# A change to a kernel

A Trainium2 kernel in raw Bass. Each change is traced through the code before it is run; then its result is given, and at the end why.

## The inputs

From the reference program:

~~~python
D_MODEL = 1024
BATCH = 1
SEQ = 512
DEPTH = 1
DEC_BATCH = 8
DEC_SEQ = 16
PAST_LEN = 256
CHUNK = 64
EPS = 1e-6
ROPE_BASE = 10000.0
RET_HEADS = 8
RET_DK = 64
RET_DV = 64
MLA_HEADS = 8
MLA_NOPE = 64
MLA_ROPE = 32
MLA_V = 64
MLA_Q_RANK = 256
MLA_KV_RANK = 256
Q_BLOCK = 128
RET_QK_W = RET_HEADS * RET_DK
RET_V_W = RET_HEADS * RET_DV
MLA_OUT_W = MLA_HEADS * MLA_V
MIX_W = RET_V_W + MLA_OUT_W
IN_COLS = 2 * RET_QK_W + 2 * RET_V_W + MLA_Q_RANK + MLA_KV_RANK + MLA_ROPE
PEER_HEADS = 8
PEER_N_KEYS = 128
PEER_N_EXPERTS = PEER_N_KEYS * PEER_N_KEYS
PEER_DK = 256
PEER_TOPK = 16
PEER_BLOCK = 256
kernel_name = 'hybrid_retention_mla_peer_stream'
_drawn_inputs = setup_inputs
def setup_inputs(seed: int = 0) -> dict:
    key = jax.random.key(seed)
    ks = jax.random.split(key, 20)
    f32 = jnp.float32
    def nrm(k, shape, scale):
        return jax.random.normal(k, shape, f32) * scale
    def gain(k, shape):
        return 1.0 + 0.02 * jax.random.normal(k, shape, f32)
    return {
        'x_prompt': nrm(ks[0], (BATCH, SEQ, D_MODEL), 1.0),
        'x_sample': nrm(ks[1], (DEC_BATCH, DEC_SEQ, D_MODEL), 1.0),
        'cache_mla_ckv': nrm(ks[2], (DEPTH, DEC_BATCH, PAST_LEN, MLA_KV_RANK), 1.0),
        'cache_mla_krope': nrm(ks[3], (DEPTH, DEC_BATCH, PAST_LEN, MLA_ROPE), 1.0),
        'state_retention': nrm(ks[4], (DEPTH, DEC_BATCH, RET_HEADS, RET_DK, RET_DV), 0.5),
        'ln1_w': gain(ks[5], (DEPTH, D_MODEL)),
        'w_in': nrm(ks[6], (DEPTH, D_MODEL, IN_COLS), D_MODEL ** -0.5),
        'ret_gn_w': gain(ks[7], (DEPTH, RET_V_W)),
        'mla_q_norm_w': gain(ks[8], (DEPTH, MLA_Q_RANK)),
        'mla_w_uq': nrm(ks[9], (DEPTH, MLA_Q_RANK, MLA_HEADS, MLA_NOPE + MLA_ROPE), MLA_Q_RANK ** -0.5),
        'mla_kv_norm_w': gain(ks[10], (DEPTH, MLA_KV_RANK)),
        'mla_w_uk': nrm(ks[11], (DEPTH, MLA_KV_RANK, MLA_HEADS, MLA_NOPE), MLA_KV_RANK ** -0.5),
        'mla_w_uv': nrm(ks[12], (DEPTH, MLA_KV_RANK, MLA_HEADS, MLA_V), MLA_KV_RANK ** -0.5),
        'w_o': nrm(ks[13], (DEPTH, MIX_W, D_MODEL), MIX_W ** -0.5),
        'ln2_w': gain(ks[14], (DEPTH, D_MODEL)),
        'peer_w_q': nrm(ks[15], (DEPTH, D_MODEL, PEER_HEADS * PEER_DK), D_MODEL ** -0.5),
        'peer_sub_keys': nrm(ks[16], (DEPTH, PEER_HEADS, 2, PEER_N_KEYS, PEER_DK // 2), (PEER_DK // 2) ** -0.5),
        'peer_u': nrm(ks[17], (DEPTH, PEER_N_EXPERTS, D_MODEL), D_MODEL ** -0.5),
        'peer_v': nrm(ks[18], (DEPTH, PEER_N_EXPERTS, D_MODEL), PEER_HEADS ** -0.5),
        'lnf_w': gain(ks[19], (D_MODEL,)),
    }
def setup_inputs(seed=0):
    import zlib
    import numpy as np
    out = dict(_drawn_inputs(seed))
    spreads = {}
    factors = {'ret_gn_w': 13.089,
     'mla_q_norm_w': 7.588,
     'mla_kv_norm_w': 2.736,
     'lnf_w': 22.76,
     'ln2_w': 13.378}
    for name, (base, spread) in spreads.items():
        noise = np.random.default_rng([zlib.crc32(name.encode()), seed]).standard_normal(out[name].shape)
        drawn = base * np.exp(spread * noise) if base else spread * noise
        out[name] = jnp.asarray(drawn.astype(out[name].dtype))
    for name, factor in factors.items():
        out[name] = (out[name] * factor).astype(out[name].dtype)
    return out
~~~

## The kernel

This version passes the check below. Parts that the changes do not touch are left out, as marked.

~~~python
from contextlib import ExitStack
import numpy as np
import concourse.bass as bass
from concourse import mybir
F32 = mybir.dt.float32
U32 = mybir.dt.uint32
ALU = mybir.AluOpType
ACT = mybir.ActivationFunctionType
AX_X = mybir.AxisListType.X
P = 128
D_MODEL = 1024
SEQ = 512
DEC_BATCH = 8
# ... lines 14 to 17 left out
HEADS = 8
HD = 64
ROPE = 32
RANK = 256
QD = HD + ROPE
IN_COLS = 4 * HEADS * HD + 2 * RANK + ROPE
PROMPT_TILES = SEQ // P
TILES = PROMPT_TILES + 1
SAMPLE = PROMPT_TILES
KD = D_MODEL // P
KEYS = 128
TOPK = 16
EXPERTS = KEYS * KEYS
HP = 2 * HEADS
# ... lines 32 to 39 stand in the diff
U_SLOTS = 7
V_SLOTS = 8
LAG = 16
SCALE = float(QD) ** -0.5
OFF_Q, OFF_K, OFF_V, OFF_G = 0, 512, 1024, 1536
OFF_CQ, OFF_CKV, OFF_KPE = 2048, 2304, 2560
# ... lines 46 to 87 stand in the diff
    return [after - before for before, after in zip(upto, upto[1:])]
def unit_span(t, step):
    before = (0, *ENDS)[t] + sum(slot_units(t)[:step])
# ... lines 91 to 103 stand in the diff
    return t - 1 if at == 0 and 1 <= t <= TILES else None
def rows_at(number):
    return range(DOTS * (number - V_AFTER), DOTS * (number - V_AFTER) + DOTS) if number >= V_AFTER else ()
# ... lines 107 to 120 left out
    same = (i[:, None] // DEC_SEQ) == (i[None, :] // DEC_SEQ)
# ... lines 122 to 137 left out
def build(nc, a, out):
    g_sample = [float(np.exp(v * DEC_SEQ)) for v in log_decay()]
    ctx = ExitStack()
    with ctx:
        def sb(name, shape, dt=F32):
            return ctx.enter_context(nc.sbuf_tensor(name, shape, dt))
        def sem(name):
# ... lines 145 to 157 stand in the diff
        cos64 = sb("cos64", [P, TILES, HD // 2])
        sin64 = sb("sin64", [P, TILES, HD // 2])
        cos32 = sb("cos32", [P, TILES, ROPE // 2])
# ... lines 161 to 168 left out
        ident = sb("ident", [P, P])
        ln1 = sb("ln1", [P, KD])
        ln2 = sb("ln2", [P, D_MODEL])
# ... lines 172 to 178 left out
        krt = keys_all[0:ROPE, 2048:2560]
# ... lines 180 to 192 stand in the diff
        def wv(lo, n, parts=P, dt=None):
            return work[0:parts, lo:lo + n]
        def three(ap, k):
            return ap.rearrange("p (k n) -> p k n", k=k)
# ... lines 197 to 204 left out
        urow = [rows[:, i, :] for i in range(U_SLOTS)]
        vrow = [rows[:, U_SLOTS + i, :] for i in range(V_SLOTS)]
# ... lines 207 to 221 left out
        cq_t = three(wv(R + 512, 256), 2)
        ckvt_s = three(wv(R + 768, 256), 2)
        krt_s = wv(R + 1024, 128, ROPE)
        qpe = wv(R + 1152, 256)
        ptmp = wv(R + 1408, 256)
# ... lines 227 to 233 stand in the diff
        prob_t = [wv(R + 5824 + 512 * i, 512) for i in range(2)]
# ... lines 235 to 243 left out
        PART = HEADS // PARTS
# ... lines 245 to 248 left out
        ti = three(wv(MIX + 256, 256).bitcast(U32), HP)
        tif = three(wv(MIX + 512, 256), HP)
# ... lines 251 to 261 stand in the diff
            return F[i][0:parts, :].rearrange("p (k n) -> p k n", k=8)
# ... lines 263 to 275 left out
        xt_ok, mm_in, ev_in = sem("xt_ok"), sem("mm_in"), sem("ev_in")
        xt_pair_ok, ev_pj = sem("xt_pair_ok"), sem("ev_pj")
# ... lines 278 to 280 left out
        mm_ss, ev_ss, mm_su, ev_su, vm_ok = sem("mm_ss"), sem("ev_ss"), sem("mm_su"), sem("ev_su"), sem("vm_ok")
# ... lines 282 to 286 left out
        mm_qn, ev_qn, tr_pe, ev_pe, mm_ql, ev_ql = (sem("mm_qn"), sem("ev_qn"), sem("tr_pe"), sem("ev_pe"),
                                                    sem("mm_ql"), sem("ev_ql"))
# ... lines 289 to 293 left out
        ms_2, root_2, x2_ok, tr_x2, ev_x2 = sem("ms_2"), sem("root_2"), sem("x2_ok"), sem("tr_x2"), sem("ev_x2")
        ev_pq, mm_ps, ev_ps = sem("ev_pq"), sem("mm_ps"), sem("ev_ps")
        bd_ok, be_ok, picks_ok = sem("bd_ok"), sem("be_ok"), sem("picks_ok")
# ... lines 297 to 309 stand in the diff
        def pieces(t):
# ... lines 311 to 313 left out
        def _(sp):
# ... lines 315 to 318 left out
            for dst, name in ((cos64, "cos64"), (sin64, "sin64"), (dmask, "d_prompt")):
                sp.dma_start(dst[:, :, :], a[name]).then_inc(consts_in[0], 16)
            for dst, name in ((k_prompt, "k_prompt"), (ident, "ident")):
                sp.dma_start(dst[:, :], a[name]).then_inc(consts_in[0], 16)
# ... lines 323 to 341 left out
            for t in range(TILES):
# ... lines 343 to 398 left out
                if t in PAIRED:
                    for b in range(IN_BLOCKS):
                        n = block_base(t) + KD + HP + b
                        sp.wait_ge(wblk_used, n - WB + 1)
                        if b < IN_BLOCKS - 1:
                            dst, src = wblk[:, n % WB, :], a["w_in"][b // 4, :, D_MODEL * (b % 4):D_MODEL * (b % 4 + 1)]
                        else:
                            dst, src = wblk[:, n % WB, 0:KD * ROPE], a["w_in_pe"]
# ... lines 407 to 414 left out
            sp.wait_ge(y_out, 16 * TILES)
            sp.wait_ge(outs_done, 16 * (1 + SAMPLE + TILES))
# ... lines 417 to 419 left out
        def _(pool):
            for cb, buf in loads:
                if cb in (3, 4):
# ... lines 423 to 429 stand in the diff
                t, pick = divmod(n, PICKS)
                if n % PART_PICKS == 0:
                    pool.wait_ge(picks_ok, n // PART_PICKS + 1)
                if n >= U_SLOTS:
                    pool.wait_ge(dot_ok, n - U_SLOTS + 1)
                nc.gpsimd.indirect_dma_start(urow[n % U_SLOTS], None, a["u"],
                                             bass.IndirectOffsetOnAxis(eidx[:, t % 2, pick:pick + 1], 0)
# ... lines 437 to 454 stand in the diff
            def project_first(cb, buf):
                pe.wait_ge(win_in[buf], 16 * (1 + (cb in (3, 4))))
                pe.wait_ge(xt_ok, KD)
                if cb >= 4:
                    pe.wait_ge(ev_in, cb - 3)
# ... lines 460 to 466 left out
            def project(t, b):
# ... lines 468 to 471 left out
                if b % 4 == 0:
                    if cb < 2:
                        pe.wait_ge(ev_ps, 4 * t + 3 + cb)
                    else:
                        pe.wait_ge(ev_pj, 12 * p + 2 * (cb - 1))
# ... lines 477 to 482 left out
                                  start=(k == 0), stop=(k == KD - 1), skip_group_check=True)
# ... lines 484 to 491 stand in the diff
                    dst = f4(g, HD)
# ... lines 493 to 495 left out
            def ret_scores(t):
# ... lines 497 to 502 left out
            def ret_sums(t):
# ... lines 504 to 531 left out
            w4 = w_uq[:, :, :].rearrange("p k (h d) -> p k h d", h=HEADS)
            def turn_c(t):
# ... lines 534 to 541 left out
                tr(F[3][0:ROPE, 0:P], kpe, ident[:, :]).then_inc(tr_c, 1)
            def q_rope(t):
                pe.wait_ge(ev_c, t + 1)
                for k in range(2):
# ... lines 546 to 559 stand in the diff
                    for g, bank in ((0, 3), (1, 0)):
                        for i in range(4):
# ... lines 562 to 575 stand in the diff
                n = t * HEADS + u
                if u == 0:
                    pe.wait_ge(ev_ql, 4 * (t + 1))
# ... lines 579 to 581 left out
                dst = F[u % 2]
# ... lines 583 to 636 left out
            def w_o(t, i):
# ... lines 638 to 646 left out
            def turn_x2(t):
                pe.wait_ge(x2_ok, t + 1)
# ... lines 649 to 663 stand in the diff
                    n = block_base(t) + KD + hp
# ... lines 665 to 669 left out
            def key_scores(t, g):
# ... lines 671 to 675 left out
                for i in range(4):
# ... lines 677 to 699 stand in the diff
                else:
                    pe.wait_ge(ev_in, NIN)
# ... lines 702 to 704 left out
                last.then_inc(sum_ok, 1)
# ... lines 706 to 722 stand in the diff
                for number in unit_span(t, step):
                    unit(number)
            for t in range(TILES):
                for number, (step, i, _) in enumerate(steps_of(t)):
# ... lines 727 to 757 left out
                    elif step == "query":
                        if i < HEADS:
                            query(t, i)
                        if i >= 2 and i % 2 == 0:
# ... lines 762 to 775 stand in the diff
            copy = nc.scalar.copy
# ... lines 777 to 796 left out
            def project(t, cb):
# ... lines 798 to 801 left out
                nc.scalar.activation(pj[:, 512 * cb:512 * cb + w], F[2 * (cb % 2)][:, 0:w], ACT.Copy,
                                     scale=rstd1[:, t + 1:t + 2]).then_inc(ev_pj, 1)
                if 3 * p + cb // 2 > 0:
                    act.wait_ge(stored[cb % 2], 16 * (3 * p + cb // 2))
                nc.scalar.activation(stage[:, cb % 2, 0:w], F[2 * (cb % 2) + 1][:, 0:w], ACT.Copy,
                                     scale=rstd1[:, t + 2:t + 3]).then_inc(ev_pj, 1)
                act.wait_ge(ev_pj, 12 * p + 2 * cb + 2)
                act.dma_start(proj_d[p, :, 512 * cb:512 * cb + w], stage[:, cb % 2, 0:w]
                              ).then_inc(stored[cb % 2], 16)
            def turn_qk(t):
# ... lines 812 to 814 left out
                for g in range(4):
                    act.wait_ge(tr_qk, 4 * t + g + 1)
                    dst = (q_t, q_t, k_t, k_t)[g][:, 4 * (g % 2):4 * (g % 2) + 4, :]
                    copy(dst, f4(g, HD)).then_inc(ev_qk, 1)
                nc.scalar.activation(sgm, pj[:, OFF_G:OFF_G + 512], ACT.Exp, scale=-1.0).then_inc(eg_ok, 1)
            def spread_copy(t, dst, g, src):
                if t < SAMPLE:
                    return copy(dst[:, 4 * g:4 * g + 4, :], src)
                by_seq = dst.rearrange("p b (h s) -> p b h s", h=HEADS)[:, :, 4 * g:4 * g + 4, :]
                return copy(by_seq, src.rearrange("p h (b s) -> p b h s", b=DEC_BATCH))
            def turn_c(t):
                act.wait_ge(tr_c, t + 1)
                copy(cq_t, f4(2)[:, 0:2, :])
                kt, rt = (ckvt[:, :, P * t:P * t + P], krt[:, P * t:P * t + P]) if t < SAMPLE else (ckvt_s, krt_s)
# ... lines 829 to 837 stand in the diff
                        act.wait_ge(tr_pe, 2 * t + g + 1)
                        spread_copy(t, qpe_t, g, f4(bank, ROPE)).then_inc(ev_pe, 1)
                for g in range(2):
                    bank = ((1, 2), (3, 0))[k][g]
                    act.wait_ge(mm_ql, 4 * t + 2 * k + g + 1)
                    spread_copy(t, qlat[:, k, :, :], g, f4(bank)).then_inc(ev_ql, 1)
            def exps(t, u):
                n = t * HEADS + u
                nk = nkeys(t)
                act.wait_ge(nm_ok, n + 1)
                if u >= 2:
                    act.wait_ge(tr_p, n - 1)
                nc.scalar.activation(prob[u % 2][:, 0:nk], F[u % 2][:, 0:nk], ACT.Exp, scale=SCALE,
                                     bias=stat[:, 24 + u % 2:25 + u % 2],
                                     accum_out=stat[:, 26 + u % 2:27 + u % 2]).then_inc(exp_ok, 1)
# ... lines 853 to 862 left out
            def copy_values(t, u):
                act.wait_ge(mm_pv, t * HEADS + u + 1)
                src = F[3][:, 0:256].rearrange("p (k n) -> p k n", k=2)
# ... lines 866 to 872 left out
            def values_up(t):
                act.wait_ge(mm_mo, t + 1)
                copy(mix[:, 512:1024], F[0][:, :]).then_inc(ev_mo, 1)
            def turn_mix(t):
                for g in range(2):
                    act.wait_ge(tr_mix, 2 * t + g + 1)
                    copy(mix_t[:, 4 * g:4 * g + 4, :], f4(1 + g)).then_inc(ev_mix, 1)
            def turn_x2(t):
                for g in range(2):
                    act.wait_ge(tr_x2, 2 * t + g + 1)
                    copy(x2_t[:, 4 * g:4 * g + 4, :], f4(1 + g)).then_inc(ev_x2, 1)
            def copy_queries(t, g):
# ... lines 885 to 887 left out
                copy(pq_t[:, 4 * g:4 * g + 4, :], f4(3 if g % 2 == 0 else 0)).then_inc(ev_pq, 1)
            def copy_key_scores(t, g):
                act.wait_ge(mm_ps, 4 * t + g + 1)
                copy(sc[:, 4 * g:4 * g + 4, :], f4(1 + g % 2)).then_inc(ev_ps, 1)
# ... lines 892 to 915 stand in the diff
                if t >= 1:
                    act.wait_ge(y_out, 16 * t)
                nc.scalar.activation(ybuf[:, :], acc[:, :], ACT.Square, accum_out=stat[:, 36:37]).then_inc(sq_f, 1)
# ... lines 919 to 926 stand in the diff
                for number in unit_span(t, step):
                    unit(number)
            for t in range(TILES):
                for number, (step, i, _) in enumerate(steps_of(t)):
                    if step == "turn_qk":
                        turn_qk(t)
                    elif step == "silu":
                        act.wait_ge(ms_gn, t + 1)
                        nc.scalar.activation(stat[:, 8:16], stat[:, 0:8], ACT.Sqrt).then_inc(root_gn, 1)
                    elif step == "latents":
                        act.wait_ge(ms_c, t + 1)
                        nc.scalar.activation(stat[:, 18:20], stat[:, 16:18], ACT.Sqrt).then_inc(root_c, 1)
# ... lines 939 to 955 left out
                    elif step == "norm2":
                        act.wait_ge(ms_2, t + 1)
                        nc.scalar.activation(stat[:, 31:32], stat[:, 30:31], ACT.Sqrt).then_inc(root_2, 1)
                    elif step == "turn_x2":
                        turn_x2(t)
                    elif step == "query":
# ... lines 962 to 964 left out
                            copy_queries(t, i // 2)
# ... lines 966 to 985 stand in the diff
            v = nc.vector
            steps = [0]
            def link(ins):
                steps[0] += 1
                ins.then_inc(dve_step, 1)
                dve.wait_ge(dve_step, steps[0])
            def row(ap, n):
                return ap.unsqueeze(2).to_broadcast([ap.shape[0], ap.shape[1], n])
            def mid(ap, n):
                return ap.unsqueeze(1).to_broadcast([ap.shape[0], n, ap.shape[1]])
            def rotate(dst, src, tmp, cos, sin, heads, half):
# ... lines 997 to 1107 left out
            def maxima(t, u):
# ... lines 1109 to 1116 left out
                v.tensor_scalar(stat[:, 24 + u % 2:25 + u % 2], stat[:, 20 + u % 2:21 + u % 2], -SCALE, None,
                                ALU.mult).then_inc(nm_ok, 1)
            def normalise(t, u):
# ... lines 1120 to 1123 left out
                v.tensor_scalar(prob[u % 2][:, 0:nk], prob[u % 2][:, 0:nk], stat[:, 28 + u % 2:29 + u % 2], None,
                                ALU.mult).then_inc(p_ok, 1)
            def residual(t):
                h = hbuf[:, t % 2, :]
                dve.wait_ge(wblk_used, block_base(t) + KD)
# ... lines 1129 to 1135 stand in the diff
                if t == 0:
# ... lines 1137 to 1143 stand in the diff
                    last = v.max(vals[:, i, 0:8], values_of(i))
# ... lines 1145 to 1161 left out
            def pairs(part):
                heads = slice(PART * part, PART * part + PART)
# ... lines 1164 to 1166 left out
            def places(t, part):
                heads = slice(PART * part, PART * part + PART)
# ... lines 1169 to 1175 left out
            def look_up(part, c):
                heads = slice(PART * part, PART * part + PART)
                link(v.tensor_tensor(hot3, row(sm[4 + c], TOPK), mid(count16[:, :], PART_PICKS), ALU.is_equal))
                link(v.tensor_tensor(hot, hot, tif4[:, heads, c, :].unsqueeze(2).to_broadcast(wide), ALU.mult))
                link(v.tensor_reduce(sm[6 + c], hot3, AX_X, ALU.add))
# ... lines 1181 to 1187 stand in the diff
                v.tensor_tensor(three(gate[:, t % 2, cols], PART), three(sm[1], PART), row(stat[:, 48:48 + PART], TOPK),
                                ALU.mult).then_inc(picks_ok, 1)
            def key_top16(t, g):
                dve.wait_ge(ev_ps, 4 * t + g + 1)
# ... lines 1192 to 1223 stand in the diff
                v.tensor_scalar(stat[:, 37:38], stat[:, 36:37], 1.0 / D_MODEL, EPS, ALU.mult, ALU.add
                                ).then_inc(ms_f, 1)
                dve.wait_ge(root_f, t + 1)
                link(v.reciprocal(stat[:, 39:40], stat[:, 38:39]))
# ... lines 1228 to 1236 stand in the diff
                    finish(finish_at(number))
# ... lines 1238 to 1240 left out
            for t in range(TILES):
                for number, (step, i, _) in enumerate(steps_of(t)):
# ... lines 1243 to 1292 left out
                    elif step == "picks":
                        for c in range(2):
# ... lines 1295 to 1308 stand in the diff
    from concourse.bass_utils import run_bass_kernel_spmd as _run
    x = {k: np.asarray(v) for k, v in inputs.items()}
    con = np.ascontiguousarray
# ... lines 1312 to 1316 left out
    arrays.update(
# ... lines 1318 to 1320 left out
        w_in=con(x["w_in"][0][:, 0:2560].reshape(KD, P, 5, 512).transpose(2, 1, 0, 3).reshape(5, P, KD * 512)),
        w_in_pe=con(x["w_in"][0][:, 2560:].reshape(KD, P, ROPE).transpose(1, 0, 2).reshape(P, KD * ROPE)),
# ... lines 1323 to 1329 stand in the diff
        subk=con(x["peer_sub_keys"][0].reshape(HP, KEYS, P).transpose(2, 0, 1)),
        u=con(x["peer_u"][0]),
# ... lines 1332 to 1335 left out
        state=con(x["state_retention"][0].transpose(1, 2, 0, 3).reshape(HEADS, HD, DEC_BATCH * HD)),
# ... lines 1337 to 1354 left out
~~~

## The check

Each version is built for the chip and then run in the instruction-level simulator with its race detector on. The run must end, and the outputs must be finite and agree with the reference within bounds. A version can fail by a data race, a semaphore race, a deadlock, NaN or inf, wrong values, a read of memory that it has not written, or a refusal by the build. The simulator fills memory that was never written with NaN and refuses most reads of bytes that still belong to an earlier tile.

## Change 1, to the kernel above

~~~diff
--- before.py
+++ after.py
@@ -32,8 +32,10 @@
 PICKS = HEADS * TOPK
 PARTS = 2
 PART_PICKS = PICKS // PARTS
-PAIRS = P // 2
-NGROUPS = TILES * PARTS
+GROUP = 32
+SHARE = P // GROUP
+ITEMS = P // SHARE
+NGROUPS = TILES * PICKS // GROUP
 PAIRED = (0, 2)
 IN_BLOCKS = 21
 ST_BUFS = 5
@@ -46,42 +48,40 @@
 MASKED = -1e30
 LOWEST = -3.0e38
 def boundary(t):
-    checks = [("keys", 2, 1.7), ("keys", 3, 1.7), ("pairs", 1, 0.5), ("best", 2, 1.4), ("best", 3, 1.4),
-              ("places", 1, 0.4), ("picks", 1, 2.6), ("gates", 1, 0.8)]
+    checks = [("keys", 2, 7), ("keys", 3, 7), ("turn_idx", 0, 2), ("pairs", 1, 3), ("best", 2, 6), ("best", 3, 6),
+              ("places", 1, 2), ("picks", 1, 13), ("gates", 1, 2)]
     if t not in PAIRED:
-        return checks
-    cuts = (0, 0, 1, 2, 3, 4, 6, 8, IN_BLOCKS)
+        return checks + [("turn_idx", 1, 2)]
+    cuts = {0: (0, 1, 3, 5, 6, 8, 9, 10, 11, 12), 2: (0, 1, 3, 4, 6, 7, 9, 10, 13, 16)}[t]
     out = []
     for i, check in enumerate(checks):
         out.append(check)
-        out += [("project", b, 0.4) for b in range(cuts[i], cuts[i + 1])]
-    return out
+        out += [("project", b, 4) for b in range(cuts[i], cuts[i + 1])]
+    return out + [("turn_idx", 1, 2)] + [("project", b, 7) for b in range(cuts[-1], IN_BLOCKS)]
 def block_base(t):
     return t * (KD + HP) + IN_BLOCKS * sum(s < t for s in PAIRED)
 def steps_of(t):
-    attend = (1.2, 1.4, 2.5, 2.5, 2.0)[t]
-    states = [("state", i, 0.8) for i in range(HEADS)] if t == SAMPLE else []
-    second_part = [("weigh", PARTS * (t - 2) + 1, 0.3)] if t >= 2 else []
-    first_part = [("weigh", PARTS * (t - 1), 0.3)] if t >= 1 else []
-    return ([("rotate", 0, 2.2), ("turn_qk", 0, 1.8), ("ret_scores", 0, 1.1), ("ret_sums", 0, 1.4)] + states
-            + [("ret_norm", 0, 1.4), ("silu", 0, 1.2), ("stats", 0, 0.5), ("latents", 0, 0.6)] + second_part
-            + [("turn_c", 0, 0.6), ("q_rope", 0, 0.5), ("q_nope", 0, 1.5), ("q_lat", 0, 1.5), ("q_lat", 1, 0.8)]
+    attend = (4, 5, 6, 8, 7)[t]
+    states = [("state", i, 5) for i in range(HEADS)] if t == SAMPLE else []
+    return ([("rotate", 0, 9), ("turn_qk", 0, 6), ("ret_scores", 0, 6), ("ret_sums", 0, 8)] + states
+            + [("ret_norm", 0, 11), ("silu", 0, 14), ("stats", 0, 2), ("latents", 0, 4)]
+            + [("turn_c", 0, 3), ("q_rope", 0, 4), ("q_nope", 0, 6), ("q_lat", 0, 6), ("q_lat", 1, 4)]
             + [("attend", i, attend) for i in range(HEADS + 3)]
-            + [("values_up", 0, 0.9), ("turn_mix", 0, 0.9)]
-            + [("w_o", i, 1.5) for i in range(4)]
-            + [("residual", 0, 1.5), ("norm2", 0, 1.0)] + first_part + [("turn_x2", 0, 0.9)]
-            + [("query", i, 1.5) for i in range(HEADS + 1)] + boundary(t) + [("turn_idx", 0, 0.3)])
+            + [("values_up", 0, 11), ("turn_mix", 0, 4)]
+            + [("w_o", i, 6) for i in range(4)]
+            + [("residual", 0, 5), ("norm2", 0, 4), ("turn_x2", 0, 5)]
+            + [("query", i, 7) for i in range(6)] + [("query", 6, 9), ("query", 7, 9), ("query", 8, 15)] + boundary(t))
 DOTS = 2
 UNITS = PICKS // DOTS
-PART_UNITS = PART_PICKS // DOTS
-V_AFTER = PART_UNITS + LAG // DOTS
+GROUP_UNITS = GROUP // DOTS
+V_AFTER = GROUP_UNITS + LAG // DOTS
 ALL_UNITS = UNITS * TILES + V_AFTER
-ENDS = (13, 56, 122, 185, 249)
+ENDS = (17, 58, 122, 186, 250)
 EARLY = ((("pairs", 1), ("best", 3), ("places", 1), ("gates", 1))
-         + tuple(("project", b) for b in range(IN_BLOCKS - 9, IN_BLOCKS)))
+         + tuple(("project", b) for b in range(IN_BLOCKS - 9, IN_BLOCKS)) + (("project", 14), ("project", 16), ("project", 18), ("project", 20)))
 def slot_units(t):
     if t == 0:
-        return [int((step, i) in EARLY) for step, i, _ in steps_of(t)]
+        return [EARLY.count((step, i)) for step, i, _ in steps_of(t)]
     shares = [share for _, _, share in steps_of(t)]
     total = ENDS[t] - ENDS[t - 1]
     upto = [round(total * sum(shares[:i]) / sum(shares)) for i in range(len(shares) + 1)]
@@ -91,13 +91,8 @@
     return range(before, before + slot_units(t)[step])
 def units_left():
     return range(ENDS[SAMPLE], ALL_UNITS)
-def weigh_at(number):
-    g, at = divmod(number - 1, PART_UNITS)
-    return g - 1 if at == 0 and PARTS * SAMPLE <= g <= NGROUPS else None
-def weigh_bank(g):
-    return 0 if g % 2 == 0 and g < PARTS * SAMPLE else 1
-def fill_at(number):
-    g, at = divmod(number - LAG // DOTS, PART_UNITS)
+def group_at(number, later):
+    g, at = divmod(number - later, GROUP_UNITS)
     return g - 1 if at == 0 and 1 <= g <= NGROUPS else None
 def finish_at(number):
     t, at = divmod(number - V_AFTER + 1, UNITS)
@@ -145,13 +140,13 @@
             return ctx.enter_context(nc.semaphore(name))
         proj_d = nc.dram_tensor("proj_d", (len(PAIRED), P, IN_COLS), F32, kind="Internal").ap()
         rows = sb("rows", [P, U_SLOTS + V_SLOTS, D_MODEL])
-        spread_w = sb("spread_w", [P, PAIRS * ROPE])
+        spread_w = sb("spread_w", [P, 2, ITEMS * ROPE])
         WB = 3
         wblk = sb("wblk", [P, WB, D_MODEL])
         PJ, MIX, R = 0, 3072, 4096
         work = sb("work", [P, R + 8896])
         w_uq = sb("w_uq", [P, 2, HEADS * QD])
-        w_ukt = sb("w_ukt", [HD, HEADS, RANK])
+        w_ukt = sb("w_ukt", [P, HEADS // 2, RANK])
         w_uv = sb("w_uv", [P, 2, HEADS * HD])
         subk = sb("subk", [P, HP, KEYS])
         dmask = sb("dmask", [P, HEADS, P])
@@ -180,13 +175,13 @@
         st_buf = [keys_all[0:HD, 512 * i:512 * i + 512] for i in range(ST_BUFS)]
         state = sb("state", [HD, HEADS, HD])
         hbuf = sb("hbuf", [P, 2, D_MODEL])
-        xn2 = sb("xn2", [P, D_MODEL])
+        xn2 = sb("xn2", [P, 2, D_MODEL])
         ybuf = sb("ybuf", [P, D_MODEL])
         eidx = sb("eidx", [P, 2, PICKS], U32)
         gate = sb("gate", [P, 2, PICKS])
         pair_idx = sb("pair_idx", [P, 2, PICKS], U32)
-        dots = sb("dots", [P, 2, PART_PICKS])
-        pair_w = sb("pair_w", [P, PAIRS])
+        dots = sb("dots", [P, 2, GROUP])
+        wgt = sb("wgt", [P, SHARE, GROUP])
         ssq1 = sb("ssq1", [P, TILES])
         rstd1 = sb("rstd1", [P, TILES])
         stat = sb("stat", [P, 64])
@@ -227,7 +222,7 @@
         kpe = wv(R + 1664, ROPE)
         ktmp = wv(R + 1696, ROPE)
         qpe_t = three(wv(R + 1728, 1024, ROPE), HEADS)
-        qn_t = three(wv(R + 2752, 1024, HD), HEADS)
+        qn_t = three(wv(R + 2752, 512), HEADS // 2)
         prob = [wv(R + 2752 + 512 * i, 512) for i in range(2)]
         qlat = wv(R + 3776, 2048).rearrange("p (k h n) -> p k h n", k=2, h=HEADS)
         qlat_s = wv(R + 3776, 2048).rearrange("p (k b m) -> p k b m", k=2, b=DEC_BATCH)
@@ -251,11 +246,10 @@
         bv = three(wv(MIX + 768, 128), HEADS)
         bj = three(wv(MIX + 896, 128).bitcast(U32), HEADS)
         sm = [wv(R + 6144 + PART_PICKS * i, PART_PICKS) for i in range(8)]
-        eidx_f = wv(R + 6656, 2 * PICKS)
-        wgt2 = wv(MIX + 512, 2 * PART_PICKS)
+        eidx_f = [wv(R + 6656 + 256 * i, 256) for i in range(PARTS)]
         F = [ctx.enter_context(nc.psum_tensor(f"F{i}", [P, 512], F32)) for i in range(4)]
         acc = ctx.enter_context(nc.psum_tensor("acc", [P, D_MODEL], F32))
-        xps = ctx.enter_context(nc.psum_tensor("xps", [P, D_MODEL], F32))
+        W = [ctx.enter_context(nc.psum_tensor(f"W{i}", [P, 512], F32)) for i in range(2)]
         def f4(i, parts=P):
             return F[i][0:parts, :].rearrange("p (k n) -> p k n", k=4)
         def f8(i, parts=P):
@@ -297,13 +291,13 @@
         eidx_f_ok, tr_idx, idx_ok = sem("eidx_f_ok"), sem("tr_idx"), sem("idx_ok")
         u_in = [sem(f"u_in{i}") for i in range(U_SLOTS)]
         v_in = [sem(f"v_in{i}") for i in range(V_SLOTS)]
-        xps_ok, dot_ok, rows_done = sem("xps_ok"), sem("dot_ok"), sem("rows_done")
-        gel_ok, wgt_ok, tr_w, ev_w, spread_zero, spread_ok = (sem("gel_ok"), sem("wgt_ok"), sem("tr_w"), sem("ev_w"),
-                                                              sem("spread_zero"), sem("spread_ok"))
+        dot_ok, rows_done = sem("dot_ok"), sem("rows_done")
+        gel_ok, wgt_ok, tr_w, spread_zero, spread_ok = (sem("gel_ok"), sem("wgt_ok"), sem("tr_w"),
+                                                        sem("spread_zero"), sem("spread_ok"))
         sq_f, ms_f, root_f, y_done = sem("sq_f"), sem("ms_f"), sem("root_f"), sem("y_done")
         loads = [(0, 0), (1, 1), (2, 2), (3, 0), (4, 1), (5, 3)]
         NIN = len(loads)
-        banks = [acc[:, 0:512], acc[:, 512:1024], xps[:, 0:512], xps[:, 512:1024]]
+        banks = [acc[:, 0:512], acc[:, 512:1024], W[0][:, :], W[1][:, :]]
         width = [512] * 5 + [ROPE]
         def nkeys(t):
             return P * (t + 1) if t < SAMPLE else PAST + DEC_SEQ
@@ -423,7 +417,7 @@
                     pool.wait_ge(mm_in, cb - 2)
                 src = a["w_in"][cb] if cb < 5 else a["w_in_pe"]
                 pool.dma_start(win[buf].rearrange("p k n -> p (k n)"), src).then_inc(win_in[buf], 16)
-            nc.gpsimd.memset(spread_w[:, :], 0.0).then_inc(spread_zero, 1)
+            nc.gpsimd.memset(spread_w[:, :, :], 0.0).then_inc(spread_zero, 1)
             pool.wait_ge(mm_in, NIN)
             pool.wait_ge(sq_done, TILES)
             def gather_u(n):
@@ -437,18 +431,18 @@
                                              ).then_inc(u_in[n % U_SLOTS], 16)
             def gather_v(n):
                 t, item = divmod(n, PICKS)
-                if item == 0:
-                    pool.wait_ge(idx_ok, 2 * (t + 1))
+                if item % PART_PICKS == 0:
+                    pool.wait_ge(idx_ok, SHARE * (n // PART_PICKS + 1))
                 if n >= V_SLOTS:
                     pool.wait_ge(rows_done, n - V_SLOTS + 1)
                 nc.gpsimd.indirect_dma_start(vrow[n % V_SLOTS], None, a["v"],
                                              bass.IndirectOffsetOnAxis(pair_idx[:, t % 2, item:item + 1], 0)
                                              ).then_inc(v_in[n % V_SLOTS], 16)
-            for n in range(TILES * PICKS + PART_PICKS + LAG):
+            for n in range(TILES * PICKS + GROUP + LAG):
                 if n < TILES * PICKS:
                     gather_u(n)
-                if n >= PART_PICKS + LAG:
-                    gather_v(n - PART_PICKS - LAG)
+                if n >= GROUP + LAG:
+                    gather_v(n - GROUP - LAG)
         @block.tensor
         def _(pe):
             mm, tr = nc.tensor.matmul, nc.tensor.transpose
@@ -484,8 +478,6 @@
                 last.then_inc(wblk_used, 1)
             def turn_qk(t):
                 pe.wait_ge(qk_ok, t + 1)
-                if t >= 1:
-                    pe.wait_ge(idx_ok, 2 * t)
                 if t - 1 in PAIRED:
                     pe.wait_ge(ev_pj, 12 * (t // 2 + 1))
                 for g in range(4):
@@ -546,14 +538,11 @@
                     last = mm(F[0][:, 0:256], cq_t[:, k, :], w4[:, k, :, HD:QD], start=(k == 0), stop=(k == 1))
                 last.then_inc(mm_pe, 1)
             def q_nope(t):
-                if t >= 2:
-                    pe.wait_ge(ev_w, PARTS * (t - 2) + 2)
-                for g in range(2):
-                    for i in range(4):
-                        for k in range(2):
-                            last = mm(f4(1 + g, HD)[:, i, :], w4[:, k, 4 * g + i, 0:HD], cq_t[:, k, :],
-                                      start=(k == 0), stop=(k == 1))
-                    last.then_inc(mm_qn, 1)
+                for h in range(HEADS):
+                    half = slice(HD * (h % 2), HD * (h % 2) + HD)
+                    for k in range(2):
+                        last = mm(f4(1)[half, h // 2, :], w4[:, k, h, 0:HD], cq_t[:, k, :], start=(k == 0), stop=(k == 1))
+                last.then_inc(mm_qn, 1)
             def q_lat(t, k):
                 if k == 0:
                     pe.wait_ge(qpe_ok, t + 1)
@@ -562,14 +551,15 @@
                             h = 4 * g + i
                             last = tr(f4(bank, ROPE)[:, i, :], qpe[:, ROPE * h:ROPE * h + ROPE], ident[:, :])
                         last.then_inc(tr_pe, 1)
-                    pe.wait_ge(ev_qn, 2 * (t + 1))
+                    pe.wait_ge(ev_qn, t + 1)
                 else:
                     pe.wait_ge(ev_pe, 2 * (t + 1))
                 for g in range(2):
                     bank = ((1, 2), (3, 0))[k][g]
                     for i in range(4):
                         h = 4 * g + i
-                        last = mm(f4(bank)[:, i, :], w_ukt[:, h, P * k:P * k + P], qn_t[:, h, :],
+                        half = slice(HD * (h % 2), HD * (h % 2) + HD)
+                        last = mm(f4(bank)[:, i, :], w_ukt[half, h // 2, P * k:P * k + P], qn_t[half, h // 2, :],
                                   start=True, stop=True)
                     last.then_inc(mm_ql, 1)
             def scores(t, u):
@@ -649,15 +639,13 @@
                 for g in range(2):
                     for i in range(4):
                         k = 4 * g + i
-                        last = tr(f4(1 + g)[:, i, :], xn2[:, P * k:P * k + P], ident[:, :])
+                        last = tr(f4(1 + g)[:, i, :], xn2[:, t % 2, P * k:P * k + P], ident[:, :])
                     last.then_inc(tr_x2, 1)
             def query(t, i):
                 if i == 0:
                     pe.wait_ge(ev_x2, 2 * (t + 1))
                 g = i // 2
                 bank = 3 if g % 2 == 0 else 0
-                if t >= 1 and i == 2:
-                    pe.wait_ge(ev_w, PARTS * (t - 1) + 1)
                 if g >= 2 and i % 2 == 0:
                     pe.wait_ge(ev_pq, 4 * t + g - 1)
                 for hp in (2 * i, 2 * i + 1):
@@ -677,23 +665,20 @@
                     hp = 4 * g + i
                     last = mm(f4(1 + g % 2)[:, i, :], pq_t[:, hp, :], subk[:, hp, :], start=True, stop=True)
                 last.then_inc(mm_ps, 1)
-            def turn_idx(t):
-                pe.wait_ge(eidx_f_ok, PARTS * (t + 1))
-                if t in PAIRED:
-                    pe.wait_ge(ev_pj, 12 * (t // 2) + 10)
-                for part in range(PARTS):
-                    last = tr(F[1][:, P * part:P * part + P], eidx_f[:, P * part:P * part + P], ident[:, :])
+            def turn_idx(t, part):
+                pe.wait_ge(eidx_f_ok, PARTS * t + part + 1)
+                if t >= 1:
+                    pe.wait_ge(idx_ok, SHARE * (PARTS * (t - 1) + part + 1))
+                for g in range(2):
+                    last = tr(W[1][:, 256 * part + P * g:256 * part + P * g + P], eidx_f[part][:, P * g:P * g + P],
+                              ident[:, :])
                 last.then_inc(tr_idx, 1)
             def weigh(g):
                 pe.wait_ge(wgt_ok, g + 1)
-                if g >= PARTS * SAMPLE - 1:
-                    pe.wait_ge(idx_ok, 2 * TILES)
-                    pe.wait_ge(ev_w, g)
-                elif g % 2 == 0:
-                    pe.wait_ge(ms_2, g // 2 + 2)
-                elif g // 2 + 2 == SAMPLE:
-                    pe.wait_ge(ev_ss, HEADS)
-                tr(F[weigh_bank(g)][:, 0:P], wgt2, ident[:, :]).then_inc(tr_w, 1)
+                if g >= 2:
+                    pe.wait_ge(spread_ok, g - 1)
+                tr(W[0][:, P * (g % 2):P * (g % 2) + P], wgt[:, :, :].rearrange("p q k -> p (q k)"), ident[:, :]
+                   ).then_inc(tr_w, 1)
             def first_sum(t):
                 if t >= 1:
                     pe.wait_ge(y_done, t)
@@ -706,17 +691,19 @@
             def add_row(q):
                 if q % PICKS == 0:
                     first_sum(q // PICKS)
-                if q % PAIRS == 0:
-                    pe.wait_ge(spread_ok, q // PAIRS + 1)
+                g, i = divmod(q, ITEMS)
+                if i == 0:
+                    pe.wait_ge(spread_ok, g + 1)
                 pe.wait_ge(v_in[q % V_SLOTS], 16 * (q // V_SLOTS + 1))
-                i = q % PAIRS
-                at = 512 * (i % 4) + ROPE * (i // 4)
+                at = 256 * (i % 4) + ROPE * (i // 4)
                 for c in range(2):
                     last = mm(acc[ROPE * (i % 4):ROPE * (i % 4) + ROPE, 512 * c:512 * c + 512],
-                              spread_w[:, at:at + ROPE], vrow[q % V_SLOTS][:, 512 * c:512 * c + 512],
+                              spread_w[:, g % 2, at:at + ROPE], vrow[q % V_SLOTS][:, 512 * c:512 * c + 512],
                               start=False, stop=False, skip_group_check=True)
                 last.then_inc(rows_done, 1)
             def unit(number):
+                if group_at(number, 6) is not None:
+                    weigh(group_at(number, 6))
                 for n in rows_at(number):
                     add_row(n)
             def run_units(t, step):
@@ -762,14 +749,10 @@
                             key_scores(t, i // 2 - 1)
                     elif step == "project":
                         project(t, i)
-                    elif step == "weigh":
-                        weigh(i)
                     elif step == "turn_idx":
-                        turn_idx(t)
+                        turn_idx(t, i)
                     run_units(t, number)
             for number in units_left():
-                if weigh_at(number) is not None:
-                    weigh(weigh_at(number))
                 unit(number)
         @block.scalar
         def _(act):
@@ -829,9 +812,8 @@
                 copy(kt, f4(2)[:, 2:4, :])
                 copy(rt, F[3][0:ROPE, 0:P]).then_inc(ev_c, 1)
             def q_nope(t):
-                for g in range(2):
-                    act.wait_ge(mm_qn, 2 * t + g + 1)
-                    copy(qn_t[:, 4 * g:4 * g + 4, :], f4(1 + g, HD)).then_inc(ev_qn, 1)
+                act.wait_ge(mm_qn, t + 1)
+                copy(qn_t, f4(1)).then_inc(ev_qn, 1)
             def q_lat(t, k):
                 if k == 0:
                     for g, bank in ((0, 3), (1, 0)):
@@ -892,24 +874,20 @@
             def exp_gates(t, part):
                 act.wait_ge(bd_ok, PARTS * t + part + 1)
                 nc.scalar.activation(sm[1], sm[0], ACT.Exp).then_inc(be_ok, 1)
-            def weigh(g):
-                act.wait_ge(dot_ok, PART_PICKS * (g + 1))
+            def gelu(g):
+                act.wait_ge(dot_ok, GROUP * (g + 1))
                 nc.scalar.activation(dots[:, g % 2, :], dots[:, g % 2, :], ACT.Gelu).then_inc(gel_ok, 1)
+            def fill(g):
                 act.wait_ge(tr_w, g + 1)
-                bank = F[weigh_bank(g)]
-                for half in range(2):
-                    last = copy(pair_w[HD * half:HD * half + HD, :], bank[HD * half:HD * half + HD, half:P:2])
-                last.then_inc(ev_w, 1)
-            def fill(g):
-                act.wait_ge(ev_w, g + 1)
-                if g == 0:
+                if g < 2:
                     act.wait_ge(spread_zero, 1)
                 else:
-                    act.wait_ge(rows_done, PAIRS * g)
-                for half in range(2):
-                    part = slice(HD * half, HD * half + HD)
-                    dst = spread_w[part, :].rearrange("p (j x) -> p j x", j=4)[:, :, half:512:34]
-                    last = copy(dst, pair_w[part, :].rearrange("p (j m) -> p j m", j=4))
+                    act.wait_ge(rows_done, ITEMS * (g - 1))
+                for q in range(SHARE):
+                    part = slice(GROUP * q, GROUP * q + GROUP)
+                    src = W[0][part, P * (g % 2):P * (g % 2) + P].rearrange("p (j x) -> p j x", j=4)[:, :, q:ROPE:SHARE]
+                    dst = spread_w[part, g % 2, :].rearrange("p (j x) -> p j x", j=4)[:, :, q:256:ROPE + SHARE]
+                    last = copy(dst, src)
                 last.then_inc(spread_ok, 1)
             def finish(t):
                 act.wait_ge(rows_done, PICKS * (t + 1))
@@ -919,8 +897,10 @@
                 act.wait_ge(ms_f, t + 1)
                 nc.scalar.activation(stat[:, 38:39], stat[:, 37:38], ACT.Sqrt).then_inc(root_f, 1)
             def unit(number):
-                if fill_at(number) is not None:
-                    fill(fill_at(number))
+                if group_at(number, 0) is not None:
+                    gelu(group_at(number, 0))
+                if group_at(number, 6) is not None:
+                    fill(group_at(number, 6))
                 if finish_at(number) is not None:
                     finish(finish_at(number))
             def run_units(t, step):
@@ -966,20 +946,16 @@
                         if i >= 2 and i % 2 == 0:
                             copy_key_scores(t, i // 2 - 1)
                         if i == 8:
+                            exp_gates(t, 0)
                             if t in PAIRED:
                                 scale_pair(t)
-                            exp_gates(t, 0)
                     elif step == "project":
                         if i % 4 == 3 or i == IN_BLOCKS - 1:
                             project(t, i // 4)
                     elif step == "picks":
                         exp_gates(t, i)
-                    elif step == "weigh":
-                        weigh(i)
                     run_units(t, number)
             for number in units_left():
-                if weigh_at(number) is not None:
-                    weigh(weigh_at(number))
                 unit(number)
         @block.vector
         def _(dve):
@@ -1129,7 +1105,7 @@
                 dve.wait_ge(xres_in, 16 * (t + 1))
                 v.tensor_tensor(h[:, 0:512], h[:, 0:512], F[3][:, :], ALU.add)
                 link(v.tensor_tensor(h[:, 512:1024], h[:, 512:1024], F[0][:, :], ALU.add))
-                link(v.tensor_tensor_reduce(xn2[:, :], h, h, 1.0, 0.0, ALU.mult, ALU.add, stat[:, 30:31]))
+                link(v.tensor_tensor_reduce(xn2[:, t % 2, :], h, h, 1.0, 0.0, ALU.mult, ALU.add, stat[:, 30:31]))
                 v.tensor_scalar(stat[:, 30:31], stat[:, 30:31], 1.0 / D_MODEL, EPS, ALU.mult, ALU.add
                                 ).then_inc(ms_2, 1)
             def norm2(t):
@@ -1137,7 +1113,7 @@
                     dve.wait_ge(gains_in, 16 * 3)
                 dve.wait_ge(root_2, t + 1)
                 link(v.reciprocal(stat[:, 31:32], stat[:, 31:32]))
-                v.scalar_tensor_tensor(xn2[:, :], hbuf[:, t % 2, :], stat[:, 31:32], ln2[:, :],
+                v.scalar_tensor_tensor(xn2[:, t % 2, :], hbuf[:, t % 2, :], stat[:, 31:32], ln2[:, :],
                                        ALU.mult, ALU.mult).then_inc(x2_ok, 1)
             def top16(span, values_of, vals, idx):
                 for i in span:
@@ -1181,7 +1157,9 @@
             def gates(t, part):
                 cols = slice(PART_PICKS * part, PART_PICKS * part + PART_PICKS)
                 link(v.scalar_tensor_tensor(eidx[:, t % 2, cols], sm[6], float(KEYS), sm[7], ALU.mult, ALU.add))
-                v.tensor_copy(three(eidx_f[:, P * part:P * part + P], 2), mid(eidx[:, t % 2, cols], 2)).then_inc(eidx_f_ok, 1)
+                v.tensor_copy(eidx_f[part].rearrange("p (g q k) -> p g q k", g=2, q=SHARE),
+                              three(eidx[:, t % 2, cols], 2).unsqueeze(2).to_broadcast([P, 2, SHARE, GROUP])
+                              ).then_inc(eidx_f_ok, 1)
                 dve.wait_ge(be_ok, PARTS * t + part + 1)
                 link(v.tensor_reduce(stat[:, 48:48 + PART], three(sm[1], PART), AX_X, ALU.add))
                 link(v.reciprocal(stat[:, 48:48 + PART], stat[:, 48:48 + PART]))
@@ -1192,32 +1170,29 @@
                 top16(range(4 * g, 4 * g + 4), lambda i: sc[:, i, :], tv, ti)
             def best(i):
                 top16(range(2 * i, 2 * i + 2), lambda i: candf[:, i % PART, :], bv, bj)
-            def turn_idx(t):
-                dve.wait_ge(tr_idx, t + 1)
-                for half in range(2):
-                    part = slice(HD * half, HD * half + HD)
-                    src = F[1][part, 0:2 * P].rearrange("p (h j x) -> p h j x", h=PARTS, j=4)[:, :, :, half:ROPE:2]
-                    dst = pair_idx[part, t % 2, :].rearrange("p (h m j) -> p h j m", h=PARTS, j=4)
-                    v.tensor_copy(dst, src).then_inc(idx_ok, 1)
+            def turn_idx(t, part):
+                dve.wait_ge(tr_idx, PARTS * t + part + 1)
+                for q in range(SHARE):
+                    held = slice(GROUP * q, GROUP * q + GROUP)
+                    src = W[1][held, 256 * part:256 * part + 256].rearrange("p (g j x) -> p g j x", g=2, j=4)
+                    dst = pair_idx[held, t % 2, PART_PICKS * part:PART_PICKS * part + PART_PICKS]
+                    v.tensor_copy(dst.rearrange("p (g m j) -> p g j m", g=2, j=4), src[:, :, :, q:ROPE:SHARE]
+                                  ).then_inc(idx_ok, 1)
             def weigh(g):
-                t, part = divmod(g, PARTS)
-                cols = slice(PART_PICKS * part, PART_PICKS * part + PART_PICKS)
+                t, at = divmod(g, PICKS // GROUP)
+                cols = slice(GROUP * at, GROUP * at + GROUP)
                 dve.wait_ge(gel_ok, g + 1)
                 if g >= 1:
                     dve.wait_ge(tr_w, g)
-                v.tensor_tensor(three(wgt2, 2), mid(dots[:, g % 2, :], 2), mid(gate[:, t % 2, cols], 2), ALU.mult
+                v.tensor_tensor(wgt[:, :, :], mid(dots[:, g % 2, :], SHARE), mid(gate[:, t % 2, cols], SHARE), ALU.mult
                                 ).then_inc(wgt_ok, 1)
-            def first_dot(t):
-                if t >= 1:
-                    dve.wait_ge(dot_ok, PICKS * t)
-                else:
-                    dve.wait_ge(ev_in, NIN)
-                v.tensor_copy(xps[:, :], xn2[:, :]).then_inc(xps_ok, 1)
-                dve.wait_ge(xps_ok, t + 1)
             def dot(n):
-                g, k = divmod(n, PART_PICKS)
+                g, k = divmod(n, GROUP)
+                if n % PICKS == 0:
+                    dve.wait_ge(x2_ok, n // PICKS + 1)
                 dve.wait_ge(u_in[n % U_SLOTS], 16 * (n // U_SLOTS + 1))
-                v.tensor_tensor_reduce(urow[n % U_SLOTS], urow[n % U_SLOTS], xps[:, :], 1.0, 0.0, ALU.mult, ALU.add,
+                v.tensor_tensor_reduce(urow[n % U_SLOTS], urow[n % U_SLOTS],
+                                       xn2[:, n // PICKS % 2, :], 1.0, 0.0, ALU.mult, ALU.add,
                                        dots[:, g % 2, k:k + 1]).then_inc(dot_ok, 1)
             def finish(t):
                 dve.wait_ge(sq_f, t + 1)
@@ -1228,9 +1203,9 @@
                 v.scalar_tensor_tensor(ybuf[:, :], acc[:, :], stat[:, 39:40], lnf[:, :],
                                        ALU.mult, ALU.mult).then_inc(y_done, 1)
             def unit(number):
+                if group_at(number, 1) is not None:
+                    weigh(group_at(number, 1))
                 if number < UNITS * TILES:
-                    if number % UNITS == 0:
-                        first_dot(number // UNITS)
                     for n in range(DOTS * number, DOTS * number + DOTS):
                         dot(n)
                 if finish_at(number) is not None:
@@ -1295,14 +1270,10 @@
                             look_up(i, c)
                     elif step == "gates":
                         gates(t, i)
-                    elif step == "weigh":
-                        weigh(i)
                     elif step == "turn_idx":
-                        turn_idx(t)
+                        turn_idx(t, i)
                     run_units(t, number)
             for number in units_left():
-                if weigh_at(number) is not None:
-                    weigh(weigh_at(number))
                 unit(number)
 def kernel(**inputs):
     import concourse.bacc as _bacc
@@ -1323,7 +1294,8 @@
         gn=spread(x["ret_gn_w"][0]), qn=spread(x["mla_q_norm_w"][0]), kvn=spread(x["mla_kv_norm_w"][0]),
         ln2=spread(x["ln2_w"][0]), lnf=spread(x["lnf_w"]),
         w_uq=con(x["mla_w_uq"][0].reshape(RANK, HEADS * QD)),
-        w_ukt=con(x["mla_w_uk"][0].transpose(2, 1, 0)),
+        w_ukt=con(x["mla_w_uk"][0].transpose(2, 1, 0).reshape(HD, HEADS // 2, 2, RANK).transpose(2, 0, 1, 3)
+                  .reshape(P, HEADS // 2, RANK)),
         w_uv=con(x["mla_w_uv"][0].reshape(RANK, HEADS * HD)),
         w_o=con(x["w_o"][0]),
         w_q=con(x["peer_w_q"][0].reshape(KD, P, HP, P).transpose(2, 1, 0, 3).reshape(HP, P, D_MODEL)),
~~~

### Trace

1. Hunks in order.
- Constants: `GROUP = 32`, `SHARE = 4`, `ITEMS = 32`, `NGROUPS = 20`.
- Schedule: new `boundary`, `steps_of`, `V_AFTER = 24`, `ENDS`, `EARLY`; `group_at` replaces three helpers.
- Buffers: `spread_w` [P,2,1024], `w_ukt` [P,4,256], `xn2` [P,2,1024], `dots` [P,2,32], `wgt` [P,4,32]; `pair_w` goes.
- Views: `qn_t` is 512 wide on 128 partitions; `eidx_f` is two 256-wide parts; `xps` becomes banks `W[0]`, `W[1]`.
- Semaphores: `xps_ok` and `ev_w` go.
- Pool: `gather_v` waits per half tile and trails by 48.
- PE: `turn_qk`, `query` and `q_nope` lose waits; `q_nope`, `q_lat`, `turn_idx`, `weigh` and `add_row` change.
- ACT: `q_nope`, `gelu`, `fill`. DVE: `xn2` by parity, `turn_idx`, `weigh`, `dot`. Host: `w_ukt` layout.

2. Space per partition: `xn2` +4096 bytes, `w_ukt` -4096, `dots` -256, `wgt` against `pair_w` +256, `spread_w` 0. The net is 0. PSUM stays at 4 + 2 + 2 banks.

3. Schedule counts. `EARLY` holds 4 checks, 9 projects and 4 repeats: 17 = `ENDS[0]`. Each `cuts` tuple has 10 entries for 9 checks, and the tail starts at `cuts[-1]`, so all 21 blocks appear once in order. `ALL_UNITS` = 320 + 24 = 344. The last gelu is at unit 320, weigh 321, fill 326, and finish at 343. All are inside the range.

4. Index mapping. `wgt` as "(q k)" transposes to row 32q+k, column token. `fill` takes columns 32j+4m+q and writes `q:256:36`, that is 36m+q; for q=3 the last is 255, eight values. `add_row` with i=4m+j reads 256j+32m, 32 columns, in which 4m+q is the nonzero column for partitions 32q+k, and adds to PSUM partitions from 32j. The token is 32j+4m+q. `turn_idx` reads `W[1]` at the same token and writes item 4m+j through "(g m j)". Values and indices agree. Other columns stay zero from the memset over both halves, since the same positions are rewritten each time.

5. `dots` and `wgt`. Dots of group 0 are units 0..15; `gelu(0)` waits `dot_ok` 32 at unit 16. DVE `weigh(0)` at unit 17 waits `gel_ok` 1. Group 2 dots reuse slot 0 from unit 32, after `weigh(0)` on DVE. `wgt` is rewritten only after `tr_w` g. A middle group, g=7 (tile 1, at=3), takes gate columns 96:128. Group 19 gives t=4, at=3. Closed.

6. Can PE `weigh(g)` write one half of `W[0]` while ACT `fill(g-1)` reads the other half of the same bank? Its wait on `spread_ok` covers only g-1, fill g-2. `weigh(g)` is at unit 16g+22, however. Before that, at unit 16g+8, `add_row` of item 32(g-1) executed `pe.wait_ge(spread_ok, g + 1)` with its own g one lower, which requires `spread_ok` g. For g=1: unit 24 waits `spread_ok` 1, unit 38 transposes. For g=19: unit 312 waits 19, unit 326 transposes. That earlier wait orders the bank.

7. `fill(g)` overwrites slot g%2 after `rows_done` 32(g-1), exactly the rows through group g-2. PE reaches that by unit 16g+8, before the fill at 16g+22, so there is no cycle.

8. `W[1]`. Can PE `turn_idx(t,1)` meet DVE reading part 0? It needs `eidx_f_ok` 2t+2, from `gates(t,1)`, which DVE runs after its `turn_idx(t,0)`; ACT/DVE queues are strict FIFO and `gates` has links in front. For `turn_idx(t,0)` the count 2t+1 comes from `gates(t,0)`, after DVE's part 1 of t-1. `W[1]` is a bank apart from `W[0]`, so ACT and DVE reads do not meet there. First use follows the first projection, whose evacuated blocks feed tile 0's rotation and latents; those lines are left out, but the x and kpe data must have passed through them.

9. `xn2` by parity. `residual(2)` overwrites slot 0; tile 0 dots end at unit 64, and tile 2's steps begin at unit 58, with `residual` far into the 64-unit span. Tiles 3 and 4 have the same margin of 6 (122 against 128, 186 against 192). Tile t's dots begin at unit 64t, inside t+1's steps, and wait `x2_ok` t+1. The old `ev_in` wait of `first_dot` guarded `xps`, which is gone.

10. `pair_idx`. `turn_idx(2,0)` overwrites tile 0's indices. Tile 0's last gather is consumed by unit 87; DVE `finish(0)` is at unit 87, behind `rows_done` 128 through `sq_f`. That lies 29 units into tile 2's span of 64, before the boundary. Tile 4: unit 215 in 186..250. Closed.

11. Pool deadlock? Unit u needs V rows up to 2(u-24)+1, so Pool must have passed loop index 2u+1, whose U gather needs `dot_ok` 2u+1-6, met by dots of earlier units. `gather_v(64)` at loop index 112 waits `idx_ok` 8; tile 0 consumes only 8 dots before that. `gather_v(128)` at index 176 waits `idx_ok` 12 from `turn_idx(1,0)`; DVE has by then needed fewer than 116 dots. No cycle.

12. Removed F-bank waits. F no longer carries weights or indices. At tile 4 the old path to `q_nope` required `ev_ss` HEADS. Whether ACT or DVE evacuates the states, both do so before `turn_c`; PE waits for `ev_c` (ACT) in `q_rope`, and the turned latents come from DVE after its state steps. `turn_qk` follows `qk_ok`, after DVE consumed all key scores; the tiles after those in `PAIRED` keep `ev_pj`.

13. `q_nope` writes `f4(1)[half]`, column tiles 0 and 64. Each head's k=0,1 pair closes before the next start, and the start clears only its own quadrants. Output base 64 with 64 columns is legal. Host `w_ukt` gives partition 64(h%2)+d, block h//2, matching both operands of `q_lat`.

14. `q_lat` now alternates row groups 0..63 and 64..127 for neighbouring heads, writing disjoint columns of one bank on all quadrants. The Trainium skill's PSUM page says TensorE writes from different row tiles into one bank × quadrant collide when concurrent, and no wait sits between them. On a chip this is a real hazard. It also says matmuls start and complete in program order, which is no exclusion of overlap. Whether the simulator's detector orders two instructions of PE is not shown. This stays open.

15. `eidx_f[1]` grows into R+6912..7168, whose other users are in left-out lines. It is first written in `gates(t,1)`, when queries, scores and candidates are consumed, and read by PE before tile t+1's chain. `eidx_f[0]` keeps its old 256 columns. A problem would need a live constant there, and none is seen.

16. ACT order: `exp_gates(t,0)` now precedes `scale_pair`; `bd_ok` comes from DVE without needing the pair scaling in any printed line. `gates(t,1)` waits `be_ok`, and ACT's preceding units depend only on earlier DVE units.

17. No certain fault is found. The riskiest shared bank, `W[0]`, is closed by `pe.wait_ge(spread_ok, g + 1)` in `add_row`. The remaining doubt is the row-tile overlap in `q_lat`, which would appear as a PSUM conflict, then the left-out region map. The forecast is that the version passes.

Verdict before the run: it passes the check (chance of passing: 72 in 100).

### Result

The version failed with a data race.

~~~text
PsumBankConflict: PSUM bank conflict (core 0): PE WRITE(F1) and the earlier PE WRITE(F1) both use PSUM bank 1, partitions 0-31, and nothing orders them: the earlier instruction is PE instruction #120 and engine PE is only synchronized with PE instructions through #111. PSUM collision: two Tensor Engine matmuls from different row tiles (stationary operands at SBUF partitions 0 and 64, tiling mode 64x128) write the same PSUM bank quadrant (partitions 0-127 and 0-127) without ordering. The PE array runs different row tiles of one tiling mode concurrently; on trn2 this is NRT error 1004 (PSUM_COLLISION) at 4 or more fp32 columns per matmul and silently wrong sums at 1-2 columns.
Prior Instruction I-5823 :  PE Matmult wait:S[ev_qn]>=1 out=[dt.float32@F1_set:[[512, 128], [1, 128]]] in=[dt.float32@work_set+6848:[[12992, 64], [1, 128]], dt.float32@w_ukt_set:[[1024, 64], [1, 128]]] start_tensor_calc=True stop_tensor_calc=True tile_size=(64, 128) tile_position=(0, 0) 
Current Instruction I-5824 :  PE Matmult out=[dt.float32@F1_set+128:[[512, 128], [1, 128]]] in=[dt.float32@work_set+838336:[[12992, 64], [1, 128]], dt.float32@w_ukt_set+65536:[[1024, 64], [1, 128]]] start_tensor_calc=True stop_tensor_calc=True tile_size=(64, 128) tile_position=(64, 0) 
~~~

## Trying a fix

Step 14 found this fault. Instructions I-5823 and I-5824 are heads 0 and 1 of `q_lat(t, 0)`, from `half` at partitions 0 and 64, both writing F1. Each bank needs one row tile, so heads split by parity over banks, and the copies follow.

~~~diff
--- before.py
+++ after.py
@@ -558,5 +558,5 @@
                     bank = ((1, 2), (3, 0))[k][g]
                     for i in range(4):
-                        h = 4 * g + i
+                        h = 2 * i + g
                         half = slice(HD * (h % 2), HD * (h % 2) + HD)
                         last = mm(f4(bank)[:, i, :], w_ukt[half, h // 2, P * k:P * k + P], qn_t[half, h // 2, :],
@@ -801,8 +801,8 @@
                     copy(dst, f4(g, HD)).then_inc(ev_qk, 1)
                 nc.scalar.activation(sgm, pj[:, OFF_G:OFF_G + 512], ACT.Exp, scale=-1.0).then_inc(eg_ok, 1)
-            def spread_copy(t, dst, g, src):
+            def spread_copy(t, dst, heads, src):
                 if t < SAMPLE:
-                    return copy(dst[:, 4 * g:4 * g + 4, :], src)
-                by_seq = dst.rearrange("p b (h s) -> p b h s", h=HEADS)[:, :, 4 * g:4 * g + 4, :]
+                    return copy(dst[:, heads, :], src)
+                by_seq = dst.rearrange("p b (h s) -> p b h s", h=HEADS)[:, :, heads, :]
                 return copy(by_seq, src.rearrange("p h (b s) -> p b h s", b=DEC_BATCH))
             def turn_c(t):
@@ -819,9 +819,9 @@
                     for g, bank in ((0, 3), (1, 0)):
                         act.wait_ge(tr_pe, 2 * t + g + 1)
-                        spread_copy(t, qpe_t, g, f4(bank, ROPE)).then_inc(ev_pe, 1)
+                        spread_copy(t, qpe_t, slice(4 * g, 4 * g + 4), f4(bank, ROPE)).then_inc(ev_pe, 1)
                 for g in range(2):
                     bank = ((1, 2), (3, 0))[k][g]
                     act.wait_ge(mm_ql, 4 * t + 2 * k + g + 1)
-                    spread_copy(t, qlat[:, k, :, :], g, f4(bank)).then_inc(ev_ql, 1)
+                    spread_copy(t, qlat[:, k, :, :], slice(g, HEADS, 2), f4(bank)).then_inc(ev_ql, 1)
             def exps(t, u):
                 n = t * HEADS + u
~~~

Even heads write banks 1 and 3 from partition 0, odd heads banks 2 and 0 from partition 64. Head 2i+g lands in column block i, and the copies restore that order, for the sample tile too. Counts of `mm_ql` and `ev_ql` stay. The new risk is that the two `mm_ql` increments now come from different row tiles, which is safe if matmuls complete in order. A later fault of the large change may still be hidden. Chance of passing: 77 in 100.

The patched version passed the check.

The run confirms that the patched version ends, matches the reference and shows no further conflict; it was not run on a chip. The patch cures the fault: in `q_lat`, the `w_ukt` matmuls into F1 and F3 now take stationary operands from partition 0, those into F2 and F0 from partition 64. The sentence "Each bank needs one row tile" is stricter than the rule: a wait for the earlier row tile's matmul before the next one would also order the bank. It adds no wait and gives up no part of the change. The packed `w_ukt` and `qn_t` stay, and `q_lat`'s two banks can still be written concurrently. No other printed place needs mending.

## Why change 1 failed

Two TensorE writes from different row tiles of one tiling mode into one bank × quadrant collide unless software orders them, disjoint columns included. The rule is in the message and in the Trainium skill's PSUM page. Before the change `w_ukt` was [HD, HEADS, RANK] and `qn_t` lay on HD partitions, so every head started at partition 0. A chip would be harmed: both sources give error 1004 at four or more fp32 columns, and each matmul here writes 128.

The trace in hindsight. Step 14 reached the fault and quoted the rule, then left it open with "Whether the simulator's detector orders two instructions of PE is not shown". Step 17 ranked it a "remaining doubt" and forecast a pass. The skill page says that software must synchronise row tiles, and the printed loop has no wait between heads, so a documented error should have decided the forecast. Step 17's "No certain fault is found" was therefore false.

Step 13 holds, and its `q_nope` has no such fault: it reads `w4[:, k, h, 0:HD]` over all partitions, so it has one row tile.

Step 9 says that the margin of 6 holds at tiles 3 and 4. The starts 122 and 186 against 128 and 192 do give that. Its line that tile t's dots begin at unit 64t, "inside t+1's steps", is false at both ends: unit 0 is one of the 17 units in tile 0's own steps, and unit 256 comes after `ENDS[SAMPLE]` = 250, in `units_left`. Neither bears on the failure, and the patched version passes with that schedule unchanged.

Step 16 says that ACT's preceding units "depend only on earlier DVE units". That is false as written: `fill` waits for PE through `tr_w` and `rows_done`, and `finish` through `rows_done`, and those rows also need Pool's gathers. This does not bear on the failure either.

To carry over. When a change packs K=64 operands into both partition halves, list for each PSUM bank the start partitions of the stationary operands of all matmuls that write it. Two different starts of one tiling mode on the same quadrants, with no wait that covers the earlier matmul and no explicit drain between them, are a collision, whatever the columns and even though PE issues in order.
